# Transformer block with compressed attention, convolution branch, cross-attention and feed-forward layer

A Trainium2 kernel in Tile, and a series of changes to it. Each change is traced through the code, then its result is given.

The kernel streams weight chunks from DRAM on the sync queue, mostly into four rotating `w` tiles, splits most of them into a high and a low half with `split`, and multiplies the halves in three products per PSUM bank; `whole` multiplies unsplit chunks. Long-lived tensors sit in single slots `L0` to `L14`, which pass from one tensor to the next. A 31-tap depthwise convolution runs beside the projections: `taps_v` accumulates on the vector engine, `taps_g` on the scalar engine and GpSimd, and `joined` adds the partial sums `part01` and `part67` into `yt`. Both convolution streams are generators, `on_v` and `on_g`, and each `convolve` call draws a stated number of steps from them. Order comes from tracked data dependences, slot releases, and the edges that `behind` adds, among them those from the matmul kept in `last`.

## The inputs

The reference program's inputs, by name, type and shape:

~~~text
x: float32 [1, 256, 1024]
mem: float32 [1, 256, 1024]
norm_mix_g: float32 [1, 1024]
w_in: float32 [1, 1024, 6704]
conv_dw_w: float32 [1, 31, 1024]
conv_dw_b: float32 [1, 1024]
conv_ln_g: float32 [1, 1024]
conv_ln_b: float32 [1, 1024]
conv_pw_w: float32 [1, 1024, 1024]
cmp_pos: float32 [1, 2, 32, 64]
cmp_w1: float32 [1, 2, 32, 64, 64]
cmp_w2: float32 [1, 2, 64, 64]
w_out: float32 [1, 1024, 1024]
norm_x_g: float32 [1, 1024]
xq_w: float32 [1, 1024, 1024]
xkv_w: float32 [1, 1024, 2048]
xo_w: float32 [1, 1024, 1024]
norm_ffn_g: float32 [1, 1024]
ffn_in_w: float32 [1, 1024, 5632]
ffn_out_w: float32 [1, 2816, 1024]
rel_bias: float32 [32, 16]
final_norm_g: float32 [1024]
~~~

## The kernel

This version passes the check below. Parts that the changes do not touch are left out, as marked.

~~~python
import math
from contextlib import ExitStack
from itertools import chain
import concourse.bass as bass
import concourse.tile as tile
from concourse import mybir
from concourse._compat import with_exitstack
F32 = mybir.dt.float32
F32R = mybir.dt.float32r
AF = mybir.ActivationFunctionType
ALU = mybir.AluOpType
AX = mybir.AxisListType
P = 128
D = 1024
S = 256
NB = D // P
HEADS = 16
GROUPS = 4
HD = 64
TAPS = 31
PAD = TAPS - 1
D_FF = 2816
NF = D_FF // P
BUCKETS = 32
MAX_DIST = 128
EPS = 1e-6
BIG = 1e30
NCMP = 15
MIX = 6
FIRST_G, LAST_G = 21, 12
FIRST, PERIODS, AFTER, LEFT = 6, (6, 7, 5, 5, 6, 5, 4, 2), 2, 2
WARM = 10
FAST, STEPS = 7, (7, 0, 1, 2, 8, 3, 4, 5, 6)
CHUNKS = (
    [f"k{j}" for j in range(4)] + [f"u{j}" for j in range(8)]
    + ["kc", "vc"] + [f"q{j}" for j in range(4)] + ["ks", "kw", "vs", "vw"]
    + [f"ga{j}" for j in range(4)] + [f"gc{j}" for j in range(4)]
    + [f"pw{j}" for j in range(4)] + [f"wo{j}" for j in range(4)]
    + [f"xq{j}" for j in range(4)] + [f"v{j}" for j in range(4)]
    + [f"xo{j}" for j in range(4)] + [f"f{j}" for j in range(NF)]
)
CHUNK_AT = {n: i for i, n in enumerate(CHUNKS)}
PP_GMIX, PP_GX, PP_GF, PP_GO, PP_LG, PP_LB, PP_DB = (NB * i for i in range(7))
PP_DW = 7 * NB
PP_POS = PP_DW + NB * TAPS
PP_W2K = PP_POS + 32
PP_W2V = PP_W2K + P
PP_END = PP_W2V + HD
CP_ID, CP_CM, CP_HM = 0, P, P + 2
CP_GS = CP_HM + 8
CP_END = CP_GS + 3 * HEADS
def _buckets():
    half = BUCKETS // 2
    ratio = MAX_DIST // half
    res = []
    for n in range(S):
        if n < half:
            res.append(n)
            continue
        b = half
        while b < BUCKETS - 1 and n ** half >= half ** half * ratio ** (b + 1 - half):
            b += 1
        res.append(b)
    return res
def _groups():
    far = [S - 1 - (16 * n + 31) for n in range(16)]
    rows = [(_buckets()[d] + 1 if d >= 0 else 0) + 1 for d in far]
    groups, n = [], 0
    while n < 16:
        m = n
        while m < 16 and sum(rows[n:m + 1]) <= P:
            m += 1
        groups.append(list(range(n, m)))
        n = m
    return rows, groups
CROWS, CGROUPS = _groups()
RT_CB = 512
RT_END = RT_CB + 16 * HEADS
@with_exitstack
# ... lines 80 to 94 left out
):
    nc = tc.nc
    PSUM = bass.MemoryType.PSUM
    sb = ctx.enter_context(tc.tile_pool(name="sb", bufs=1))
    mmp = ctx.enter_context(tc.tile_pool(name="mmp", bufs=2, space=PSUM))
    axp = ctx.enter_context(tc.tile_pool(name="axp", bufs=1, space=PSUM))
    drp = ctx.enter_context(tc.tile_pool(name="drp", bufs=1, space=bass.MemoryType.DRAM))
    def long(name, slot, shape=(P, NB, S), dt=F32):
        return sb.tile(list(shape), dt, tag=f"L{slot}", name=name)
    def longs(names, slots, dt=F32R):
        return [long(n, i, dt=dt) for n, i in zip(names, slots)]
    def twin(name, dt=F32R, at=0):
        t = sb.tile([P, 2 * NB * S + 128], dt, tag="LL", name=name)[:, at:at + 2 * NB * S].rearrange("p (c k s) -> p c k s", c=2, k=NB)
        return t, t[:, 0], t[:, 1]
    def small(name, shape, dt=F32, tag=None, bufs=1):
        return sb.tile(shape, dt, tag=tag or name, name=name, bufs=bufs)
    def bank(name):
        four.append(0)
        if "s" in four[0] and len(four) % 2:
            return axp.tile([P, 2, S], F32, tag="s", name=name, bufs=2)
        return mmp.tile([P, 2, S], F32, tag="mm", name=name)
    four = ["s"]
    def aux(name, shape, tag, bufs):
        return axp.tile(shape, F32, tag=tag, name=name, bufs=bufs)
    def f(ap):
        return ap.bitcast(F32)
# ... lines 121 to 128 left out
    def roots(at):
        return nc.scalar.activation(table[:, at:at + 1], eps_t[:, 0:1], AF.Sqrt)
    ident = cpt[:, CP_ID:CP_ID + P]
    eps1, eps256 = eps_t[:, 0:1], eps_t[:, 1:2]
    def col(base, j):
        return ppt[:, base + j:base + j + 1]
    def split(w, shape, name):
# ... lines 136 to 143 left out
        n = 2 if name == "k1_0" else shape[1]
        with behind(*first.get(name, ())):
            copies = [nc.scalar.activation(hi[:, at:at + n], w[:, at:at + n], AF.Copy) for at in range(0, shape[1], n)]
            for at in range(0, shape[1], n):
# ... lines 148 to 152 left out
    def set_apart(name, tag, low=None):
        pair = []
        def hi():
            pair.append(sb.tile([P, 1024 + 64 if low else 2 * 1024 + 112], F32R, tag=tag, name=f"{name}h"))
            return pair[0][:, 0:1024 + 64]
        def lo():
            if low:
                return sb.tile([P, 1024 + 112], F32R, tag=low, name=f"{name}l")[:, 112:]
            return pair[0][:, 1024 + 112:]
        apart[name], aparts[name] = hi, lo
# ... lines 163 to 167 left out
    set_apart("f2_0", "L9", "L0")
    def behind(*marks):
        stack = ExitStack()
        for m in marks:
            stack.enter_context(tc.issue_after(m.ins))
        return stack
    loads, held = {}, {}
    def ahead(name, slot, pieces=(4, 4)):
        w = held[name] = long(f"{name}w", slot, (P, NB, 256))
        at = 0
        for n in pieces:
            nc.sync.dma_start(w[:, at:at + n], wst[CHUNK_AT[name]][:, at:at + n])
            at += n
    def raw(name, i):
        if name in held:
            return held[name][:, 4 * i:4 * i + 4]
        w = small(f"{name}_{i}", [P, 4, 256], tag="w", bufs=4)
        loads[f"{name}_{i}"] = nc.sync.dma_start(w, wst[CHUNK_AT[name]][:, 4 * i:4 * i + 4])
        return w
    def halved(name, i):
        return split(raw(name, i), [P, 4, 256], f"{name}_{i}")
    def half(src, name):
        if name in held:
            w = held[name]
        else:
            w = small(name, list(src.shape), tag="w", bufs=4)
        nc.sync.dma_start(w, src)
        return split(w, list(src.shape), name)
    def product(o, wh, wl, xh, xl, start, stop):
        nc.tensor.matmul(o, lhsT=wh, rhs=xh, start=start, stop=False)
        nc.tensor.matmul(o, lhsT=wh, rhs=xl, start=False, stop=False)
        nc.tensor.matmul(o, lhsT=wl, rhs=xh, start=False, stop=stop)
    last = []
    def in_line():
        return behind(*last)
    def rows(ps, w, x, i, nat=False, line=True):
        for row, (wi, xi) in enumerate(((0, 0), (0, 1), (1, 0))):
            for b in range(2):
                cs = slice(b * P, b * P + P)
                for k in range(4):
                    kb = 4 * i + k
                    lhsT, rhs = (x[xi][:, kb, cs], w[wi][:, k]) if nat else (w[wi][:, k, cs], x[xi][:, kb])
                    with in_line() if line else ExitStack():
                        mm = nc.tensor.matmul(ps[:, b], lhsT=lhsT, rhs=rhs, start=row + b + kb == 0, stop=kb == NB - 1 and row == 2 and b == 1)
            if line:
                last[:] = [mm]
            yield
    def sweep(*args, **kw):
        for _ in rows(*args, **kw):
            pass
    in_order = CHUNKS[CHUNK_AT["ks"]:CHUNK_AT["pw0"]]
    def gemm(name, x, nat=False):
        ps = bank(f"ps_{name}")
        for i in range(2):
            sweep(ps, halved(name, i), x, i, nat, name in in_order)
        return ps
    def gemm_nat(name, x):
        return gemm(name, x, True)
    def whole(name, x):
        ps = bank(f"ps_{name}")
        for i in range(2):
            w = raw(name, i)
            for k in range(4):
                kb = 4 * i + k
                for b in range(2):
                    cs = slice(b * P, b * P + P)
                    mm = nc.tensor.matmul(ps[:, b], lhsT=w[:, k, cs], rhs=x[:, kb], start=kb + b == 0, stop=kb == NB - 1 and b == 1)
        last[:] = [mm]
        return ps
    def by_halves(names, x):
        pss = [mmp.tile([P, 2, S], F32, tag="mm", name=f"ps_{n}") if j < 2 else aux(f"ps_{n}", [P, 2, S], "s", 2)
               for j, n in enumerate(names)]
        for i in range(2):
            for n, ps in zip(names, pss):
                sweep(ps, halved(n, i), x, i, line=False)
                if i:
                    yield n, ps
    def part(hi, lo, src):
        copy = nc.scalar.activation(hi, src, AF.Copy)
        low = nc.vector.tensor_tensor(out=lo, in0=src, in1=f(hi), op=ALU.subtract)
        return copy, low
    def folded(a, eng):
        n = a.shape[1]
        while n > 1:
            n //= 2
            eng.tensor_tensor(out=a[:, 0:n], in0=a[:, 0:n], in1=a[:, n:2 * n], op=ALU.add)
        return a[:, 0]
    def newton(v, name):
        I32 = mybir.dt.int32
        g, t = (small(f"{c}_{name}", [P, 2]) for c in ("nr", "nt"))
        nc.vector.tensor_scalar(out=t.bitcast(I32), in0=v.bitcast(I32), scalar1=1, scalar2=None, op0=ALU.arith_shift_right)
        nc.vector.tensor_scalar(out=g.bitcast(I32), in0=t.bitcast(I32), scalar1=-1.0, scalar2=float(0x5F3759DF), op0=ALU.mult,
                                op1=ALU.add)
        for _ in range(4):
            nc.gpsimd.tensor_tensor(out=t, in0=g, in1=g, op=ALU.mult)
            nc.gpsimd.tensor_tensor(out=t, in0=t, in1=v, op=ALU.mult)
            nc.gpsimd.tensor_scalar(out=t, in0=t, scalar1=-0.5, scalar2=1.5, op0=ALU.mult, op1=ALU.add)
            nc.gpsimd.tensor_tensor(out=g, in0=g, in1=t, op=ALU.mult)
        return g
    def rnorm(sq, name, scale=1.0, tag="o"):
# ... lines 268 to 280 left out
    def spread(r, name, tag="o"):
        ps = aux(f"sp_{name}", [P, S], tag, 1)
        for tb in range(2):
            nc.tensor.matmul(ps[:, tb * P:tb * P + P], lhsT=r[:, tb:tb + 1].to_broadcast([P, P]), rhs=ident,
                             start=True, stop=True)
        return ps
# ... lines 287 to 290 left out
    mem, h = (memh, meml), (hh, hl)
    mem_t, hf = longs(("mem_t", "hf"), (6, 9), F32)
    _, xt_t, sq = twin("xtsq", F32)
    w = held["k0"] = long("k0w", 10, (P, NB, 256))
    for at in range(0, NB, 2):
        eng = nc.sync if at == 4 else nc.scalar
        eng.dma_start(mem_t[:, at:at + 2], memt[:, at:at + 2])
        nc.sync.dma_start(w[:, at:at + 2], wst[CHUNK_AT["k0"]][:, at:at + 2])
    ahead("k1", 14, (2, 2, 4))
    for i in range(2):
        nc.sync.dma_start(xt_t[:, 4 * i:4 * i + 4], xt[:, 4 * i:4 * i + 4])
    nc.sync.dma_start(cpt, cp)
    nc.sync.dma_start(ppt, pp)
    for name, slot in (("k2", 12), ("k3", 11), ("u0", 13)):
        ahead(name, slot)
    roots(0)
    small("gap", [P, 16])
    def kx(j):
        ps = gemm(f"k{j}", mem) if j else whole("k0", mem_t)
        with behind(*first["x3"] if j > 1 else ()):
            part(kxh[:, 2 * j:2 * j + 2], kxl[:, 2 * j:2 * j + 2], ps[:])
    kx(0)
# ... lines 313 to 323 left out
    for i in range(4):
        hs = slice(2 * i, 2 * i + 2)
        for kb in (2 * i, 2 * i + 1):
            vec = nc.vector.scalar_tensor_tensor(out=hf[:, kb], in0=xt_t[:, kb], scalar=col(PP_GMIX, kb),
                                                 in1=r1, op0=ALU.mult, op1=ALU.mult)
        first[f"x{i}"] = part(hh[:, hs], hl[:, hs], hf[:, hs])
        if i == 2:
            first["k3_1"] = first["x0"][0], vec
    for name, i in (("u0_0", 2), ("u0_1", 3), ("u1_0", 3), ("u1_1", 3)):
        first[name] = first[f"x{i}"]
    for j in range(2, 4):
        kx(j)
    vp = [small(f"vt{j}", [P, 2, PAD + S], tag="vt", bufs=4) for j in range(NB // 2)]
    vt = [vp[j // 2][:, j % 2] for j in range(NB)]
    for j in range(NB // 2):
        nc.vector.memset(vp[j][:, :, :PAD], 0.0)
    yt = long("yt", 6)
    def taps_v(j, ts, out):
        acc = [aux(f"yp{j + i}", [P, S], "pt", 2) for i in range(2)]
        for t in ts:
            for i in range(2):
                k = j + i
                v, w = vt[k][:, t:t + S], col(PP_DW + TAPS * k, t)
                if t == ts[0]:
                    nc.vector.tensor_scalar(out=acc[i], in0=v, scalar1=w, scalar2=col(PP_DB, k) if t == 0 else 0.0,
                                            op0=ALU.mult, op1=ALU.add)
                else:
                    nc.vector.scalar_tensor_tensor(out=out[:, i] if t == ts[-1] else acc[i], in0=v, scalar=w,
                                                   in1=acc[i], op0=ALU.mult, op1=ALU.add)
                yield
    def taps_g(j, ts):
        y = yt[:, j:j + 2]
        for t in ts:
            pr = y if t == 0 else small(f"vw{j}_{t}", [P, 2, S], tag="vw", bufs=4)
            for i in range(2):
                v, w = vt[j + i][:, t:t + S], col(PP_DW + TAPS * (j + i), t)
                if t % MIX == MIX - 1:
                    nc.gpsimd.tensor_scalar(out=pr[:, i], in0=v, scalar1=w, scalar2=0.0, op0=ALU.mult, op1=ALU.add)
                else:
                    nc.scalar.activation(pr[:, i], v, AF.Identity, scale=w, bias=col(PP_DB, j + i) if t == 0 else 0.0)
            if t > 0:
                nc.gpsimd.tensor_tensor(out=y, in0=y, in1=pr, op=ALU.add)
            yield
    def joined(j, other):
        nc.gpsimd.tensor_tensor(out=yt[:, j:j + 2], in0=yt[:, j:j + 2], in1=other, op=ALU.add)
        yield
    part01, part67 = (small(n, [P, 2, S], tag="pr", bufs=4) for n in ("part01", "part67"))
    taps = range(TAPS)
    on_v = chain(taps_v(0, taps[FIRST_G:], part01), taps_v(2, taps, yt[:, 2:4]), taps_v(6, taps[LAST_G:], part67))
    on_g = chain(taps_g(0, taps[:FIRST_G]), joined(0, part01), taps_g(6, taps[:LAST_G]), taps_g(4, taps), joined(6, part67))
    def convolve(n_v, n_g, *marks):
        here = tc.cur_priority
        tc.cur_priority = here + 1500
        with behind(*marks):
            for _ in range(n_v):
                next(on_v, None)
            for _ in range(n_g):
                next(on_g, None)
        tc.cur_priority = here
    small("gap2", [P, 32])
    for j in range(NB):
        ps = gemm(f"u{j}", h)
        sg = small(f"sg{j}", [P, S], tag="sg", bufs=3)
        act = nc.scalar.activation(sg, ps[:, 1], AF.Sigmoid)
        vec = nc.vector.tensor_tensor(out=vt[j][:, PAD:], in0=ps[:, 0], in1=sg, op=ALU.mult)
        convolve((0, 4, 6, 6, 8, 8, 10, 12)[j], (0, 2, 3, 3, 4, 4, 4, 4)[j], act, vec)
    with behind(loads["u5_1"]):
        ahead("vc", 10)
    tables = long("tables", 12, (P, RT_END + len(CGROUPS) * S))
    relt, cbt = tables[:, 0:RT_END], tables[:, RT_END:].rearrange("p (i q) -> p i q", q=S)
    with behind(loads["u6_1"]):
        nc.sync.dma_start(relt, rel)
        nc.sync.dma_start(cbt, cb)
    rel_ps = aux("rel_ps", [P, 384], "s", 2)
    nc.tensor.matmul(rel_ps, lhsT=relt[:, 0:P], rhs=relt[:, P:512],
                     start=True, stop=True)
    nsc = small("nsc", [P, 2, HEADS, 16])
    cb_ps = aux("cb_ps", [P, 2, 16, HEADS], "s", 2)
    for qb in range(2):
        for i, ns in enumerate(CGROUPS):
            n0, n1 = ns[0], ns[-1] + 1
            nc.tensor.matmul(cb_ps[:, qb, n0:n1].rearrange("p n h -> p (n h)"), lhsT=cbt[:, i, qb * P:qb * P + P],
                             rhs=relt[:, RT_CB + 16 * n0:RT_CB + 16 * n1], start=True, stop=True)
    nc.scalar.activation(nsc, cb_ps.rearrange("p q n h -> p q h n"), AF.Copy)
    rel_sb = small("rel_sb", [HEADS, 384], tag="pr", bufs=4)
    nc.scalar.activation(rel_sb, rel_ps[:HEADS], AF.Copy)
    line = drp.tile([HEADS, 8, 384], F32, name="line")
    nc.sync.dma_start(line, rel_sb.unsqueeze(1).to_broadcast([HEADS, 8, 384]))
    row = line[:]
    def bias_of(hp):
        t = small(f"nb{hp}", [P, 2, S], tag="nb", bufs=2)
        for k in range(2):
            nc.sync.dma_start(t[:, k], bass.AP(tensor=row.tensor, offset=row.offset + 8 * 384 * (2 * hp + k) + P - 1,
                                               ap=[[384 - 16, 8], [-1, 16], [1, S]]))
        return t
    w1t = long("w1t", 14, (P, 2, 16, HD))
    with behind(loads["u7_1"]):
        nc.sync.dma_start(w1t, w1)
    zz = small("zz", [P, 2, 4 * 64], tag="pr", bufs=4)
    nc.vector.memset(zz, 0.0)
    kvt = long("kvt", 11, (P, 2, GROUPS, S))
    zins = long("zins", 13, (P, 2, 16, GROUPS, 16))
    for kv, name in enumerate(("kc", "vc")):
        ps = whole(name, hf)
        kc = kvt[:, kv]
        nc.scalar.activation(kc[0:64, 0::2, :], ps[0:64], AF.Copy)
        nc.scalar.activation(kc[64:128, 0::2, 0:S - 1], ps[0:64, :, 1:S], AF.Copy)
        nc.scalar.activation(kc[0:64, 1::2, :], ps[64:128], AF.Copy)
        act = nc.scalar.activation(kc[64:128, 1::2, 0:S - 1], ps[64:128, :, 1:S], AF.Copy)
        zin = zins[:, kv]
        nc.vector.memset(zin[:, :, :, NCMP:], 0.0)
        view = kc
        vec = nc.vector.tensor_tensor(
            out=zin[:, :, :, 0:NCMP],
            in0=bass.AP(tensor=view.tensor, offset=view.offset,
                        ap=[list(view.ap[0]), [2, 16], [S, GROUPS], [16, NCMP]]),
            in1=ppt[:, PP_POS + 16 * kv:PP_POS + 16 * kv + 16].unsqueeze(2).unsqueeze(3).to_broadcast(
                [P, 16, GROUPS, NCMP]), op=ALU.add)
        convolve(14 - 2 * kv, 5, act, vec)
    kcp = small("kcp", [P, GROUPS, 2, 16], F32R)
    vcs = small("vcs", [P, 2, HD], tag="sg", bufs=3)
    vals = long("vals", 12, (P, 2, HEADS * HD))
    vcm = vals[:, 0].rearrange("p (h d) -> p h d", h=HEADS)
    vst = vals[:, 1].rearrange("p (t b c) -> p t b c", t=2, b=2)
    def hidden():
        z_ps = aux("z_ps", [P, 64], "o", 1)
        for l in range(16):
            for kv in range(2):
                nc.tensor.matmul(z_ps[HD * kv:HD * kv + HD], lhsT=w1t[:, kv, l], rhs=zins[:, kv, l].rearrange("p g n -> p (g n)"),
                                 start=l == 0, stop=l == 15)
        zs = small("zs", [P, 64], tag="zs", bufs=2)
        nc.scalar.activation(zs, z_ps, AF.Sigmoid)
        nc.vector.tensor_tensor(out=zz[:HD, 0, :64], in0=z_ps[:HD], in1=zs[:HD], op=ALU.mult)
        nc.vector.tensor_tensor(out=zs[HD:], in0=z_ps[HD:], in1=zs[HD:], op=ALU.mult)
        nc.vector.tensor_copy(
            zz[HD:, 1].rearrange("p (g r n) -> p g r n", g=GROUPS, r=4),
            zs[HD:].rearrange("p (g n) -> p g n", g=GROUPS).unsqueeze(2).to_broadcast([HD, GROUPS, 4, 16]))
    def compressed():
        kc_ps = aux("kc_ps", [P, GROUPS, 16], "s0", 1)
        nc.tensor.matmul(kc_ps, lhsT=ppt[:, PP_W2K:PP_W2K + P], rhs=zz[:, 0, :64].rearrange("p (g n) -> p g n", g=GROUPS),
                         start=True, stop=True)
        part(kcp[:, :, 0], kcp[:, :, 1], kc_ps[:])
        vc_ps = aux("vc_ps", [P, 2, HD], "o", 1)
        for i in range(2):
            nc.tensor.matmul(vc_ps[:, i], lhsT=zz[:, 1, i * P:i * P + P], rhs=ppt[:, PP_W2V:PP_W2V + HD],
                             start=True, stop=True)
        nc.scalar.activation(vcs, vc_ps, AF.Copy)
    qt = twin("qt")[1:]
    for j in range(4):
        ps = whole(f"q{j}", hf)
        q0, q1 = ([qt[j // 2][:, 4 * (j % 2) + 2 * b + k] for b in range(2)] for k in range(2))
        for b in range(2):
            nc.scalar.activation(q0[b][0:64], ps[0:64, b], AF.Copy, scale=-0.125)
            act = nc.scalar.activation(q1[b][64:128], ps[64:128, b], AF.Copy, scale=-0.125)
        for b in range(2):
            nc.vector.scalar_tensor_tensor(out=q0[b][64:128], in0=ps[0:64, b], scalar=-0.125, in1=f(q0[b][0:64]),
                                           op0=ALU.mult, op1=ALU.subtract)
            vec = nc.vector.scalar_tensor_tensor(out=q1[b][0:64], in0=ps[64:128, b], scalar=-0.125, in1=f(q1[b][64:128]),
                                                 op0=ALU.mult, op1=ALU.subtract)
        convolve((12, 11, 8, 0)[j], 5, act, vec)
        with behind(*last):
            if j == 0:
                hidden()
            elif j == 2:
                compressed()
    kdh, kdl = (long(n, i, (P, GROUPS, 2, S), F32R) for n, i in (("kdh", 10), ("kdl", 14)))
    for br, name in enumerate(("ks", "kw")):
        ps = gemm(name, h)
        for lo, g in ((0, 0), (64, 1)):
            for to in (lo, 64 - lo):
                act = nc.scalar.activation(kdh[to:to + 64, g::2, br], ps[lo:lo + 64], AF.Copy)
        for lo, g in ((0, 0), (64, 1)):
            for to in (lo, 64 - lo):
                vec = nc.vector.tensor_tensor(out=kdl[to:to + 64, g::2, br], in0=ps[lo:lo + 64],
                                              in1=f(kdh[lo:lo + 64, g::2, br]), op=ALU.subtract)
        convolve(0, 3, act, vec)
    for br, name in enumerate(("vs", "vw")):
        ps = gemm_nat(name, h)
        act = nc.scalar.activation(vst[:, :, br], ps, AF.Copy)
        convolve(2 * TAPS * br, 3 - 3 * br, act, splits[name + "_1"][1])
    ng = 3 * HEADS
    wg = small("wg", [P, NB, 64])
    nc.sync.dma_start(wg, wgn)
    g_ps = aux("g_ps", [P, S], "s0", 1)
    for kb in range(NB):
        nc.tensor.matmul(g_ps[64 * (kb % 2):64 * (kb % 2) + 64], lhsT=wg[:, kb], rhs=hf[:, kb], start=kb < 2, stop=kb >= NB - 2)
    sgn = small("sgn", [P, S], tag="sg", bufs=3)
    igd = small("igd", [P, HEADS, 2, 2])
    igc = small("igc", [P, 2, HEADS])
    convolve(0, 2, nc.scalar.activation(sgn, g_ps, AF.Copy))
    sga, sgc = longs(("sga", "sgc"), (11, 13), F32)
    ysum = small("ysum", [P, 2, S], tag="vw", bufs=4)
    def layer_norm_sum():
        nc.gpsimd.tensor_tensor(out=ysum, in0=yt[:, 0:2], in1=yt[:, 2:4], op=ALU.add)
        for j in (6, 4):
            nc.gpsimd.tensor_tensor(out=ysum, in0=ysum, in1=yt[:, j:j + 2], op=ALU.add)
        return folded(ysum, nc.gpsimd)
# ... lines 521 to 535 left out
    def layer_norm_scale(r):
        rl = small("rl", [P, S], tag="sg", bufs=3)
        nc.scalar.activation(rl, spread(r, "l"), AF.Copy)
        for j in range(0, NB, 2):
            js = slice(j, j + 2)
            nc.vector.tensor_tensor(out=yt[:, js], in0=yt[:, js], in1=rl.unsqueeze(1).to_broadcast([P, 2, S]), op=ALU.mult)
    def gate(j, few=iter(())):
        ps = bank(f"ps_ga{j}")
        for i in range(2):
            for _ in rows(ps, halved(f"ga{j}", i), h, i):
                for _ in range(3):
                    next(few, None)
        return nc.scalar.activation(sga[:, 2 * j:2 * j + 2], ps, AF.Copy if j == 3 else AF.Sigmoid)
# ... lines 549 to 552 left out
    def qh(hd, qb):
        return qt[hd // 8][:, hd % 8, qb * P:qb * P + P]
    def compressed_scores():
        for qb in range(2):
            cs_ps = aux(f"cs_ps{qb}", [P, HEADS, 2, 16], "pt", 2)
            for hd in range(HEADS):
                with in_line():
                    last[:] = [nc.tensor.matmul(cs_ps[:, hd], lhsT=qh(hd, qb), rhs=kcp[:, hd // 4], start=True, stop=True)]
                yield
            for i in range(2):
                nc.vector.tensor_tensor(out=nsc[:, qb], in0=cs_ps[:, :, i], in1=nsc[:, qb], op=ALU.add)
# ... lines 564 to 570 left out
    nc.vector.reciprocal(igc, sgt[:, :, 0:HEADS])
    vec = nc.vector.reciprocal(igd.rearrange("p h t b -> p t b h"),
                               sgt[:, :, HEADS:3 * HEADS].rearrange("p t (b h) -> p t b h", b=2))
    hm = cpt[:, CP_HM:CP_HM + 8].unsqueeze(2).to_broadcast([P, 8, HD])
    with behind(vec):
        for i in range(2):
            nc.vector.tensor_tensor(out=vcm[:, 8 * i:8 * i + 8], in0=vcs[:, i].unsqueeze(1).to_broadcast([P, 8, HD]), in1=hm,
                                    op=ALU.mult)
    convolve(0, TAPS, splits["ga1_0"][0])
    four[0] = ""
    mark = gate(2, few)
    for _ in few:
        pass
    def compressed_weights(*marks):
        mc = small("mc", [P, 2, HEADS])
        with behind(*marks, mins_of[1]):
            nc.vector.tensor_reduce(out=mc, in_=nsc, axis=AX.X, op=ALU.min)
            nc.vector.tensor_tensor(out=nsc, in0=nsc, in1=mc.unsqueeze(3).to_broadcast([P, 2, HEADS, 16]), op=ALU.subtract)
            with behind(copies[0]):
                nc.scalar.activation(nsc, nsc, AF.Exp, scale=-1.0)
            nc.vector.tensor_reduce(out=sumc, in_=nsc, axis=AX.X, op=ALU.add)
            nc.vector.scalar_tensor_tensor(out=sumc, in0=sumc, scalar=1e-30, in1=igc, op0=ALU.max, op1=ALU.mult)
            nc.vector.reciprocal(sumc, sumc)
            nc.vector.tensor_tensor(out=sumc, in0=sumc, in1=cpt[:, CP_CM:CP_CM + 2].unsqueeze(2).to_broadcast([P, 2, HEADS]), op=ALU.mult)
            nc.vector.tensor_tensor(out=nsc, in0=nsc, in1=sumc.unsqueeze(3).to_broadcast([P, 2, HEADS, 16]), op=ALU.mult)
    def heads_of(hp):
        return 2 * hp, 2 * hp + 1
    def scores(hp):
# ... lines 599 to 603 left out
        def later_half(hd):
            s1 = aux(f"s1_{hd}", [P, 2, S], "s", 2)
            with in_line():
                for i, t in enumerate((kdh, kdl)):
                    mm = nc.tensor.matmul(s1, lhsT=qh(hd, 1), rhs=t[:, g].rearrange("p b t -> p (b t)"), start=i == 0, stop=i == 1)
            last[:] = [mm]
            s1s.append(s1)
# ... lines 611 to 621 left out
        for k, hd in enumerate(heads_of(hp)):
            p1.append(small(f"p1_{hd}", [P, 2, S], tag="pr", bufs=4))
            for br in range(2):
                with behind(red):
                    low = nc.vector.tensor_tensor_reduce(out=p1[k][:, br], in0=s1s[k][:, br], in1=nbp[:, k], scale=1.0, scalar=3e38,
                                                   op0=ALU.add, op1=ALU.min, accum_out=mins[:, hd, 1, br:br + 1])
# ... lines 628 to 631 left out
    def weights(hp, p0, p1, *late):
        exp = []
        for qb in range(2):
            for k, hd in enumerate(heads_of(hp)):
                for br in range(2):
                    t = p1[k][:, br] if qb else p0[:, k, br]
                    with behind(*late) if qb else ExitStack():
                        exp.append(nc.scalar.activation(t, t, AF.Exp, scale=-1.0, bias=mins[:, hd, qb, br:br + 1],
                                                        accum_out=sums[:, hd, qb, br:br + 1]))
# ... lines 641 to 652 left out
    def turned(name, srcs):
        ps = aux(f"pt_{name}", [P, 4, P], *(("pt", 2) if name[0] == "a" else ("s0", 1)))
        with in_line():
            for i, src in enumerate(srcs):
                mm = nc.tensor.transpose(ps[:, i], src, ident)
        last[:] = [mm]
        t = small(f"ptt_{name}", [P, 4, P], tag="vt" if name[0] == "a" else "vw", bufs=4)
        copies.append(nc.scalar.activation(t, ps, AF.Copy))
        return t
# ... lines 662 to 686 left out
    def gated(g, o_ps):
        gs = slice(2 * g, 2 * g + 2)
        nc.vector.tensor_tensor(out=sga[:, gs], in0=o_ps, in1=sga[:, gs], op=ALU.mult)
    mins_of = []
    p = [scores(0)]
    late = gate(3)
    with behind(mark):
        exp = weights(0, *p[0], late)
    vxh, vxl = (long(n, i, (P, 2, D), F32R) for n, i in (("vxh", 2), ("vxl", 3)))
# ... lines 696 to 708 left out
    def rest(n):
        for _ in range(n):
            next(work)
# ... lines 712 to 715 left out
    for hp, n in enumerate(PERIODS):
        if hp < 7:
            p.append(scores(hp + 1))
            with behind(*copies[-3:]):
                weights(hp + 1, *p[hp + 1])
        if hp == 2:
# ... lines 722 to 727 left out
            nc.scalar.activation(pct.rearrange("p i q -> p (i q)"), pc_ps.rearrange("p i q -> p (i q)"), AF.Copy)
        with behind(*last):
            if hp == 3:
                total = rnorm(total, "l")
# ... lines 732 to 747 left out
        if hp == 1:
            with behind(*last, *copies[-3:]):
                total = layer_norm_squares(total)
        rest(AFTER)
    rest(LEFT)
    last_o = output(3, turns)
    def pw(j):
        js = slice(2 * j, 2 * j + 2)
        nc.vector.tensor_tensor(out=sgc[:, js], in0=gemm(f"pw{j}", (zh, zl)), in1=sgc[:, js], op=ALU.mult)
    def silu_and_gate(first_mark, gate_mark):
        marks = [first_mark]
        for j in range(0, NB, 2):
            js = slice(j, j + 2)
            with behind(*marks[-2:]):
                for k in (j, j + 1):
                    nc.scalar.activation(yt[:, k], yt[:, k], AF.Silu, scale=col(PP_LG, k), bias=col(PP_LB, k))
                marks.append(part(zh[:, js], zl[:, js], yt[:, js])[0])
        with behind(marks[-1], gate_mark):
            nc.scalar.activation(sga[:, 6:8], sga[:, 6:8], AF.Sigmoid)
            gated(3, last_o)
# ... lines 768 to 780 left out
    def residual(products, xin, gain, name, slots):
# ... lines 782 to 784 left out
        for j, (n, ps) in enumerate(products):
# ... lines 786 to 790 left out
            for b in range(2):
                k = 2 * j + b
                act = nc.scalar.activation(gh[:, k], xo[:, k], AF.Copy, scale=col(gain, k))
                vec = nc.vector.scalar_tensor_tensor(out=gl[:, k], in0=xo[:, k], scalar=col(gain, k), in1=f(gh[:, k]),
                                               op0=ALU.mult, op1=ALU.subtract)
                marks = act, vec
            if name == "1":
                nc.scalar.activation(s2, xo[:, js], AF.Square)
# ... lines 799 to 806 left out
    xr = long("xr", 9)
    with behind(loads["pw3_1"]):
        nc.sync.dma_start(xr, xt)
    x1, xg, acc1 = residual(by_halves([f"wo{j}" for j in range(4)], (yh, yl)), xr, PP_GX, "1", (0, 1, 6))
# ... lines 811 to 814 left out
    def first_queries():
        pss = [bank(f"ps_xq{j}") for j in range(2)]
        for i in range(2):
            for j, ps in enumerate(pss):
                sweep(ps, halved(f"xq{j}", i), xg, i)
        return pss
    def cross_queries(j):
        ps = pss[j] if j < 2 else gemm(f"xq{j}", xg)
        queries[j] = [small(f"xq{c}{j}", [P, 2 * S + 48], F32R, tag="vt", bufs=4)[:, 48:].rearrange("p (d s) -> p d s", d=2) for c in "hl"]
        marks = part(queries[j][0][:], queries[j][1][:], ps[:])
        if j == 1:
            first["xo0_0"] = first["xo0_1"] = marks
        if j == 0:
            first["xq3_1"] = marks
# ... lines 829 to 854 left out
    def cross_output(j):
        o_ps = aux(f"xo_ps{j}", [P, 2, S], ("o", "s0")[j % 2], 1)
        for xi, yi in ((0, 0), (1, 0), (0, 1)):
            for db in range(2):
                cs = slice(256 * j + db * P, 256 * j + db * P + P)
                for mb in range(2):
                    mm = nc.tensor.matmul(o_ps[:, db], lhsT=(vxh, vxl)[xi][:, mb, cs], rhs=(pxh, pxl)[yi][:, 2 * j + mb],
                                          start=xi + yi + db + mb == 0, stop=yi + db + mb == 3)
        last[:] = [mm]
        js = slice(2 * j, 2 * j + 2)
        part(oxh[:, js], oxl[:, js], o_ps[:])
# ... lines 866 to 880 left out
    def later_half(names, x):
        pss = [bank(f"ps_{n}") if j < 2 else aux(f"ps_{n}", [P, 2, S], "s", 2) for j, n in enumerate(names)]
        parts = {}
        for n, ps in zip(names, pss):
            for i in range(2):
                parts[n, i] = halved(n, i)
                if i == 0 or n == names[-1]:
                    with behind(*tail_mark) if n == names[0] else ExitStack():
                        sweep(ps, parts[n, i], x, i, line=False)
            if n == names[2]:
                for ks in ((0, 1), (2, 3)):
                    for m, qs in zip(names[:3], pss):
                        for row, (wi, xi) in enumerate(((0, 0), (0, 1), (1, 0))):
                            for b in range(2):
                                cs = slice(b * P, b * P + P)
                                for k in ks:
                                    nc.tensor.matmul(qs[:, b], lhsT=parts[m, 1][wi][:, k, cs], rhs=x[xi][:, 4 + k], start=False,
                                                     stop=k == 3 and row == 2 and b == 1)
                        if ks[1] == 3:
                            yield m, qs
        yield names[-1], pss[-1]
# ... lines 902 to 912 left out
    def left_sums(i, a, b):
        sd = small(f"sd{i}", [P, 4, P], tag="pr", bufs=4)
        lo, hi = slice(0, P), slice(P, S)
        for n, x, y, op in ((0, a[:, hi], b[:, hi], ALU.add), (1, a[:, lo], a[:, hi], ALU.subtract),
                            (2, sd[:, 0], a[:, lo], ALU.subtract), (3, b[:, lo], sd[:, 2], ALU.subtract)):
            nc.vector.tensor_tensor(out=sd[:, n], in0=x, in1=y, op=op)
        k = 2 * i
        part(uh[k // 6][:, k % 6, hi], ul[k // 6][:, k % 6, hi], sd[:, 0])
        part(sums_of[0][i], sums_of[1][i], sd[:, 1:4])
    def residual_first():
        banks = [[aux(f"fo{c}_{tb}", [P, 512], t, n) for tb, (t, n) in enumerate(ts)]
                 for c, ts in enumerate(((("pt", 2), ("pt", 2)), (("o", 1), ("s0", 1))))]
        for c in range(2):
            for tb in range(2):
                for k in range(4):
                    nc.tensor.matmul(banks[c][tb][:, k * P:k * P + P], lhsT=x2[:, 4 * c + k, tb * P:tb * P + P], rhs=ident,
                                     is_transpose=True, start=k == 0, stop=False)
        return banks
    raw_of, dif_of = {}, {}
    def pair_raw(i):
        r = raw_of[i] = long(f"for{i}", (14, 9)[i % 2], (P, 4, 512))
        for c in range(2):
            nc.sync.dma_start(r[:, 2 * c:2 * c + 2], wfo[c, :, 2 * i:2 * i + 2])
    early = []
    def early_blocks():
        r = raw_of[0]
        for n, tags in ((0, ("nb", "nb")), (1, ("nsc", "wg")), (3, ("vw", "vw"))):
            hi, lo = (small(f"foe{c}{n}", [P, 512], F32R, tag=t, bufs={"nb": 2, "vw": 4}.get(t, 1)) for c, t in zip("hl", tags))
            part(hi[:], lo[:], r[:, n])
            early.append((hi, lo))
    def pair_sums(i):
        r = raw_of[i]
        t = dif_of[i] = long(f"fot{i}", (10, 0)[i % 2], (P, 4, 512))
        for n, x, y in ((slice(0, 2), r[:, 2:4], r[:, 0:4:2]), (2, r[:, 3], t[:, 0]), (3, r[:, 1], t[:, 2])):
            nc.vector.tensor_tensor(out=t[:, n], in0=x, in1=y, op=ALU.subtract)
# ... lines 948 to 951 left out
    for j in range(NF):
        ps = gemm(f"f{j}", fgs)
        ab = small(f"ab{j}", [P, 2, S], tag="pr", bufs=4)
        nc.vector.tensor_tensor(out=ab, in0=ps, in1=rf.unsqueeze(1).to_broadcast([P, 2, S]), op=ALU.mult)
# ... lines 956 to 979 left out
    def plain_raw(i, c):
        w = small(f"fo{c}_{i}", [P, 2, 512], tag="w", bufs=4)
        nc.sync.dma_start(w, wfo[c, :, 2 * i:2 * i + 2])
        return split(w, [P, 2, 512], f"fo{c}_{i}")
    def u_of(kb, tb):
        return [u[kb // 6][:, kb % 6, tb * P:tb * P + P] for u in (uh, ul)]
    def three(o, t, w, start=False, stop=False, cs=wide):
        for n, (x, y) in enumerate(((0, 0), (1, 0), (0, 1))):
            mm = nc.tensor.matmul(o[:, cs], lhsT=t[x], rhs=w[y][:, cs], start=start and n == 0, stop=stop and n == 2)
        return mm
    def of(pair, k):
        return [w[:, k] for w in pair]
    def plain(c, tb, ws, i, stop=False, cs=wide, to=None):
        for k in range(2):
            mm = three(accs[c][tb] if to is None else to, u_of(2 * i + k, tb), of(ws[c], k),
                       to is not None and i == ends[0] and k == 0, stop and k == 1, cs)
        return mm
    def fast_step(i):
# ... lines 998 to 1012 left out
        if not shared:
            shared[:] = ([mmp.tile([P, 512], F32, tag="mm", name=f"fos{n}") for n in range(2)]
# ... lines 1015 to 1042 left out
    def total(tb, c, ps, cs=wide):
        nc.vector.tensor_tensor(out=xs[:, tb, c, cs], in0=ps[:, cs], in1=xs[:, tb, c, cs], op=ALU.add)
    def square(tb, c, cs, at):
        nc.scalar.activation(p1[:, cs], xs[:, tb, c, cs], AF.Square, accum_out=ss[:, tb, at:at + 1])
    def gained(tb, c, cs):
        return (nc.vector if c else nc.gpsimd).tensor_tensor(out=x3[:, tb, c, cs], in0=xs[:, tb, c, cs], in1=gf[:, c, cs], op=ALU.mult)
    def root(tb, at):
        nc.scalar.activation(rr[:, tb:tb + 1], ss[:, tb, at:at + 1], AF.Sqrt, scale=1.0 / D, bias=ss[:, tb, 0:1])
        r = rr[:, tb:tb + 1]
        nc.vector.reciprocal(r, r)
        return r
    def to_dram(eng, tb, c):
        eng.dma_start(out[tb * P:tb * P + P, 512 * c:512 * c + 512], x3[:, tb, c])
    def mean(tb, *more):
        nc.vector.tensor_scalar(out=ss[:, tb, 0:1], in0=ss[:, tb, 0:1], scalar1=1.0 / D, scalar2=EPS, op0=ALU.mult, op1=ALU.add)
    done = []
    for c in range(2):
        for tb in range(2):
            last_one = c == 1 and tb == 1
            for cs in (slice(0, 256), slice(256, 512)) if last_one else (wide,):
                to = None if not last_one else p7 if cs.start else p5
                with behind(*done[-1:] if last_one else ()):
                    for i in ends:
                        mm = plain(c, tb, rest[i], i, stop=i == ends[-1], cs=cs, to=to)
# ... lines 1067 to 1081 left out
            if c == 1 and tb == 0:
# ... lines 1083 to 1085 left out
                to_dram(nc.sync, 0, 0)
    with behind(mark, mean1):
        nc.vector.tensor_scalar(out=x3[:, 0, 1], in0=x3[:, 0, 1], scalar1=r0, scalar2=None, op0=ALU.mult)
    to_dram(nc.sync, 0, 1)
# ... lines 1090 to 1095 left out
_OUTS = [((S, D), "float32")]
def kernel(**inputs):
    import numpy as _np
    import concourse.bacc as _bacc
    import concourse.tile as _tile
    from concourse import mybir as _mybir
    from concourse.bass_utils import run_bass_kernel_spmd as _run
    x = {n: _np.asarray(v) for n, v in inputs.items()}
    def rows(w):
        return w.reshape(-1, P, w.shape[-1]).transpose(1, 0, 2)
    def feat(v):
        return v.reshape(NB, P).T
    win, xkv, fin = rows(x["w_in"][0]), rows(x["xkv_w"][0]), rows(x["ffn_in_w"][0])
    pw, wo, xq, xo = (rows(x[n][0]) for n in ("conv_pw_w", "w_out", "xq_w", "xo_w"))
    def two(w, a, b):
        return _np.concatenate([w[:, :, a:a + P], w[:, :, b:b + P]], axis=2)
# ... lines 1112 to 1118 left out
    for j in range(8):
        src[f"u{j}"] = two(win, P * j, D + P * j)
    for i, n in enumerate(("kc", "vc", "ks", "vs", "kw", "vw")):
        src[n] = win[:, :, 3072 + 256 * i:3328 + 256 * i]
    for j in range(NF):
        src[f"f{j}"] = two(fin, P * j, D_FF + P * j)
    wst = _np.stack([src[n] for n in CHUNKS])
    fo = rows(x["ffn_out_w"][0])
    wfo = _np.stack([fo[:, :, 512 * c:512 * c + 512] for c in range(2)])
# ... lines 1128 to 1176 left out
    for name, a in ins.items():
        a = _np.ascontiguousarray(a)
        arrays[f"in_{name}_dram"] = a
        args.append(nc.dram_tensor(f"in_{name}_dram", a.shape, _mybir.dt.from_np(a.dtype), kind="ExternalInput").ap())
    for i, (shape, dtype) in enumerate(_OUTS):
        dt = _mybir.dt.from_np(_np.dtype(dtype))
        args.append(nc.dram_tensor(f"out_{i}_dram", shape, dt, kind="ExternalOutput").ap())
# ... lines 1184 to 1189 left out
~~~

## The check

Each version is built for the chip and then run in the instruction-level simulator with its race detector on. The run must end, and the outputs must be finite and agree with the reference within bounds. A version can fail by a data race (a PSUM bank conflict among them), a semaphore race, a deadlock, NaN or inf, wrong values, a read of memory that it has not written, or a refusal by the build. The simulator fills memory that was never written with NaN and refuses most reads of bytes that still belong to an earlier tile. Tile gives a tile its slot at its first write; tiles of one tag take their slots in the order in which the code first writes them, while other ready work may be reordered; a deadlock over slots is found when the kernel is built.

## Change 1, to the kernel above

~~~diff
--- before.py
+++ after.py
@@ -1,6 +1,6 @@
 import math
 from contextlib import ExitStack
-from itertools import chain
+from itertools import chain, islice
 import concourse.bass as bass
 import concourse.tile as tile
 from concourse import mybir
@@ -27,7 +27,7 @@
 BIG = 1e30
 NCMP = 15
 MIX = 6
-FIRST_G, LAST_G = 21, 12
+FIRST_G, LAST_G, JOIN = 21, 18, 25
 FIRST, PERIODS, AFTER, LEFT = 6, (6, 7, 5, 5, 6, 5, 4, 2), 2, 2
 WARM = 10
 FAST, STEPS = 7, (7, 0, 1, 2, 8, 3, 4, 5, 6)
@@ -215,7 +215,7 @@
     def sweep(*args, **kw):
         for _ in rows(*args, **kw):
             pass
-    in_order = CHUNKS[CHUNK_AT["ks"]:CHUNK_AT["pw0"]]
+    in_order = ["kc", "vc"] + CHUNKS[CHUNK_AT["ks"]:CHUNK_AT["pw0"]]
     def gemm(name, x, nat=False):
         ps = bank(f"ps_{name}")
         for i in range(2):
@@ -387,8 +387,6 @@
         act = nc.scalar.activation(sg, ps[:, 1], AF.Sigmoid)
         vec = nc.vector.tensor_tensor(out=vt[j][:, PAD:], in0=ps[:, 0], in1=sg, op=ALU.mult)
         convolve((0, 4, 6, 6, 8, 8, 10, 12)[j], (0, 2, 3, 3, 4, 4, 4, 4)[j], act, vec)
-    with behind(loads["u5_1"]):
-        ahead("vc", 10)
     tables = long("tables", 12, (P, RT_END + len(CGROUPS) * S))
     relt, cbt = tables[:, 0:RT_END], tables[:, RT_END:].rearrange("p (i q) -> p i q", q=S)
     with behind(loads["u6_1"]):
@@ -424,7 +422,7 @@
     kvt = long("kvt", 11, (P, 2, GROUPS, S))
     zins = long("zins", 13, (P, 2, 16, GROUPS, 16))
     for kv, name in enumerate(("kc", "vc")):
-        ps = whole(name, hf)
+        ps = gemm(name, h)
         kc = kvt[:, kv]
         nc.scalar.activation(kc[0:64, 0::2, :], ps[0:64], AF.Copy)
         nc.scalar.activation(kc[64:128, 0::2, 0:S - 1], ps[0:64, :, 1:S], AF.Copy)
~~~

The change projects kc and vc with split halves through `gemm(name, h)` in the `in_order` chain, drops the early `vc` load, and moves six taps of blocks 6 and 7 to `taps_g`. Two things are to be checked: whether the `vc` halves can take `w` and split slots without a circular wait, and whether `part67` is fully written in code before `joined(6, part67)` reads it.

`raw` no longer finds `vc` in `held`, so `vc_0` and `vc_1` come from `small(..., tag="w", bufs=4)`. In code order that tag serves u6_0, u6_1, u7_0, u7_1, kc_0, kc_1, vc_0, vc_1, so `vc_0` waits for `u7_0` and `vc_1` for `u7_1`. Only `split` reads such a tile, inside its own `halved` call. In `gemm`, `sweep` traces every matmul on one pair of halves before the next `halved`, so a half's readers stand before its successor's first write. Each edge from `last` also starts at a matmul traced earlier. All these waits point backwards, and no circle closes.

With `LAST_G` 18, `on_v` holds 20 + 62 + 26 = 108 steps; steps 107 and 108 write `part67`. The calls reach 54 after `u7`, then 68, 80, 92, 103, and 111 at `q2`. `on_g` holds 21 + 1 + 18 + 31 + 1 = 72 steps, with `joined(6, part67)` last. Up to the `sgn` call 24 + 10 + 20 + 6 + 3 + 2 = 65 are drawn, so step 72 is traced after both writes.

Verdict: it passes the check.

Result: the version passed the check.

## Change 2, on top of change 1

~~~diff
--- before.py
+++ after.py
@@ -215,7 +215,7 @@
     def sweep(*args, **kw):
         for _ in rows(*args, **kw):
             pass
-    in_order = ["kc", "vc"] + CHUNKS[CHUNK_AT["ks"]:CHUNK_AT["pw0"]]
+    in_order = CHUNKS[CHUNK_AT["ks"]:CHUNK_AT["pw0"]]
     def gemm(name, x, nat=False):
         ps = bank(f"ps_{name}")
         for i in range(2):
@@ -370,7 +370,8 @@
     part01, part67 = (small(n, [P, 2, S], tag="pr", bufs=4) for n in ("part01", "part67"))
     taps = range(TAPS)
     on_v = chain(taps_v(0, taps[FIRST_G:], part01), taps_v(2, taps, yt[:, 2:4]), taps_v(6, taps[LAST_G:], part67))
-    on_g = chain(taps_g(0, taps[:FIRST_G]), joined(0, part01), taps_g(6, taps[:LAST_G]), taps_g(4, taps), joined(6, part67))
+    fourth = taps_g(4, taps)
+    on_g = chain(taps_g(0, taps[:FIRST_G]), joined(0, part01), taps_g(6, taps[:LAST_G]), islice(fourth, JOIN), joined(6, part67), fourth)
     def convolve(n_v, n_g, *marks):
         here = tc.cur_priority
         tc.cur_priority = here + 1500
@@ -437,7 +438,7 @@
                         ap=[list(view.ap[0]), [2, 16], [S, GROUPS], [16, NCMP]]),
             in1=ppt[:, PP_POS + 16 * kv:PP_POS + 16 * kv + 16].unsqueeze(2).unsqueeze(3).to_broadcast(
                 [P, 16, GROUPS, NCMP]), op=ALU.add)
-        convolve(14 - 2 * kv, 5, act, vec)
+        convolve(9, 4, act, vec)
     kcp = small("kcp", [P, GROUPS, 2, 16], F32R)
     vcs = small("vcs", [P, 2, HD], tag="sg", bufs=3)
     vals = long("vals", 12, (P, 2, HEADS * HD))
~~~

The change takes kc and vc out of `in_order`, moves `joined(6, part67)` ahead of the last taps of `fourth`, and evens out the `convolve` counts there. Two things are to be checked: whether the kc and vc matmuls need no edge from `last` to avoid a slot deadlock, and whether the calls to `convolve` issue the final `taps_v` writes of `part67` before `joined` reads it.

With both names out of `in_order`, `gemm` passes a false `line`; `rows` then opens a bare `ExitStack()` and leaves `last` alone. A kc or vc matmul needs only its halves, `h` and its bank. The `w` tiles kc_0 to vc_1 take the four slots of u6_0 to u7_1, which only `split` reads, within their `halved` calls. Each pair of halves is read by the `sweep` traced before the next `halved`, and each bank is drained by the four copies into `kvt` that follow it. Every slot is freed by instructions standing earlier in the code, so no edge is needed. `q0`'s `whole` sets `last` before `hidden()` uses it.

`on_v` has 20 + 62 + 26 = 108 steps, the last two writing `part67`. The calls draw 54 + 9 + 9 = 72, then 84, 95 and 103 in the q loop; the `vw` call offers 62 more and finishes it. `joined(6, part67)` is step 21 + 1 + 18 + 25 + 1 = 66 of `on_g`. The calls through `sgn` draw 24 + 8 + 20 + 6 + 3 + 0 + 2 = 63, so step 66 follows the `vw` call and reads written data.

Verdict: it passes the check.

Result: the version passed the check.

## Change 3, on top of change 2

~~~diff
--- before.py
+++ after.py
@@ -215,7 +215,7 @@
     def sweep(*args, **kw):
         for _ in rows(*args, **kw):
             pass
-    in_order = CHUNKS[CHUNK_AT["ks"]:CHUNK_AT["pw0"]]
+    in_order = ["kc", "vc"] + CHUNKS[CHUNK_AT["ks"]:CHUNK_AT["pw0"]]
     def gemm(name, x, nat=False):
         ps = bank(f"ps_{name}")
         for i in range(2):
~~~

The change puts kc and vc back into `in_order`, so each row of their matmuls is queued behind the matmul held in `last`. Two things are to be checked: whether every edge from `last` points to a matmul that waits on nothing queued behind it, and whether the `w` and split slots those rows hold are released in an order the following loads can use.

`rows` runs three rows of 8 matmuls per half, so kc and vc form 12 rows. Each row's matmuls get an edge from `last`, and `last[:] = [mm]` runs only after the row is traced. The last printed setter before them is `whole("k0", mem_t)`; the `u` projections pass a false `line`. The first kc row is therefore queued behind a k0 matmul, and each later row behind the row before it. Each kc or vc matmul also needs its own halves, `h` and a bank, all written or freed by instructions traced before it.

The four `w` slots go in code order: kc_0, kc_1, vc_0 and vc_1 take those of u6_0, u6_1, u7_0 and u7_1, and q0_0 to q1_1 take theirs in turn. A kc or vc `w` tile is read only by `split`, so it is released without any matmul reading it. A pair of halves is released by its own `sweep`, three chained rows traced before the next `halved`. The splits and the chained rows thus free slots in the order in which the following loads and splits ask for them, and `q0`'s `whole` then replaces `last`.

Verdict: it passes the check.

Result: the version passed the check.

## Change 4, on top of change 2

~~~diff
--- before.py
+++ after.py
@@ -27,7 +27,7 @@
 BIG = 1e30
 NCMP = 15
 MIX = 6
-FIRST_G, LAST_G, JOIN = 21, 18, 25
+FIRST_G, LAST_G, JOIN = 21, 18, 20
 FIRST, PERIODS, AFTER, LEFT = 6, (6, 7, 5, 5, 6, 5, 4, 2), 2, 2
 WARM = 10
 FAST, STEPS = 7, (7, 0, 1, 2, 8, 3, 4, 5, 6)
@@ -215,7 +215,7 @@
     def sweep(*args, **kw):
         for _ in rows(*args, **kw):
             pass
-    in_order = CHUNKS[CHUNK_AT["ks"]:CHUNK_AT["pw0"]]
+    in_order = ["kc", "vc"] + CHUNKS[CHUNK_AT["ks"]:CHUNK_AT["pw0"]]
     def gemm(name, x, nat=False):
         ps = bank(f"ps_{name}")
         for i in range(2):
~~~

The change lowers `JOIN` from 25 to 20, so `joined(6, part67)` comes five steps earlier in `on_g`, and returns kc and vc to `in_order`. Two things are to be checked: whether the kc and vc rows chained through `last` leave no circular wait, and whether the `convolve` call that reaches `joined` comes after `on_v` has issued the last writes of `part67`.

The kc and vc rows take edges from `last`, which is always a matmul traced before them: k0's first, then the preceding row. Their `w` tiles are released by `split` and their halves by their own `sweep`, both earlier in the code than the next tile's first write. No circle closes there.

`on_v` has 20 + 62 + 26 = 108 steps, and only `t == ts[-1]`, steps 107 and 108, writes `part67`; the earlier taps go to `acc`. The calls draw 54 through `u7`, 72 after kc and vc, then 84, 95 and 103 in the q loop. The calls after `ks`, `kw` and `vs` draw nothing from `on_v`.

`joined(6, part67)` is now step 21 + 1 + 18 + 20 + 1 = 61 of `on_g`. The calls draw 24, then 32, 52 after the q loop, 55, 58, and 61 with `vs`. So the third step of the `vs` call traces the GpSimd add that reads `part67` while `on_v` stands at 103. The writes come only in the `vw` call, behind that read. The add takes bytes that nothing has written, and blocks 6 and 7 never receive taps 18 to 30.

Verdict: it reads memory that it has not written, or goes out of bounds.

Result: the version read memory that it had not written, or went out of bounds.

~~~text
RuntimeError: Attempt to read data for sbuf tensor part67_365 (id: 44) accessed memory that's uninitialized
~~~
